# Projection matmul order across row halves, a shared transpose buffer for retention, and the layout of the small scratch pool

A Trainium2 kernel in Tile, reviewed for correctness before it was run.

## The reference

~~~python
import jax, jax.numpy as jnp
from jax import lax
import numpy as np
D_MODEL = 2048
BATCH = 1
SEQ = 256
DEPTH = 2
N_MIXERS = 2
N_RET_LAYERS = (DEPTH + 1) // 2
N_SWA_LAYERS = DEPTH // 2
RET_HEADS = 8
RET_QK_DIM = D_MODEL // RET_HEADS
RET_V_DIM = 2 * RET_QK_DIM
RET_VALUE_WIDTH = RET_HEADS * RET_V_DIM
RET_CHUNK = 128
RET_IN = 2 * RET_HEADS * RET_QK_DIM + 2 * RET_VALUE_WIDTH
SWA_HEAD_DIM = 64
SWA_HEADS = D_MODEL // SWA_HEAD_DIM
SWA_KV_HEADS = 4
SWA_GROUP = SWA_HEADS // SWA_KV_HEADS
SWA_WINDOW = 128
SWA_Q_WIDTH = SWA_HEADS * SWA_HEAD_DIM
SWA_KV_WIDTH = SWA_KV_HEADS * SWA_HEAD_DIM
SWA_IN = SWA_Q_WIDTH + 2 * SWA_KV_WIDTH
FFN_HIDDEN = ((-(-8 * D_MODEL // 3)) + 255) // 256 * 256
PLE_DIM = 256
NORM_EPS = 1e-6
kernel_name = "hybrid_retention_swa_sink_trunk"
def rmsnorm(x, gain):
    xf = x.astype(jnp.float32)
    inv = lax.rsqrt(jnp.mean(xf * xf, axis=-1, keepdims=True) + NORM_EPS)
    return (xf * inv * gain.astype(jnp.float32)).astype(x.dtype)
def retention_mixer(h, w_in, gn_gain, w_out):
    B, S, _ = h.shape
    H, DK, DV, C = RET_HEADS, RET_QK_DIM, RET_V_DIM, RET_CHUNK
    NC = S // C
    proj = h @ w_in
    q, k, v, g = jnp.split(proj, [H * DK, 2 * H * DK, 2 * H * DK + RET_VALUE_WIDTH], axis=-1)
    k = k * (DK ** -0.5)
    def to_chunks(t, d):
        return t.reshape(B, NC, C, H, d).transpose(1, 0, 3, 2, 4)
    qc, kc, vc = to_chunks(q, DK), to_chunks(k, DK), to_chunks(v, DV)
    log_g = jnp.log1p(-jnp.exp2(-5.0 - jnp.arange(H, dtype=jnp.float32)))
    pos = jnp.arange(C, dtype=jnp.float32)
    diff = pos[:, None] - pos[None, :]
    causal = diff >= 0
    decay_intra = jnp.where(causal, jnp.exp(log_g[:, None, None] * jnp.where(causal, diff, 0.0)), 0.0)
    q_decay = jnp.exp(log_g[:, None] * (pos + 1.0))[:, :, None]
    k_decay = jnp.exp(log_g[:, None] * (C - 1.0 - pos))[:, :, None]
    chunk_decay = jnp.exp(log_g * C)[:, None, None]
    dt = h.dtype
    decay_intra, q_decay, k_decay, chunk_decay = (a.astype(dt) for a in (decay_intra, q_decay, k_decay, chunk_decay))
    def step(state, inp):
        qb, kb, vb = inp
        scores = jnp.einsum('bhcd,bhmd->bhcm', qb, kb) * decay_intra
        o = jnp.einsum('bhcm,bhme->bhce', scores, vb) + jnp.einsum('bhcd,bhde->bhce', qb * q_decay, state)
        state = state * chunk_decay + jnp.einsum('bhcd,bhce->bhde', kb * k_decay, vb)
        return state, o
    state0 = jnp.zeros((B, H, DK, DV), dtype=dt)
    _, y = lax.scan(step, state0, (qc, kc, vc))
    y = y.transpose(1, 0, 3, 2, 4).reshape(B, S, H, DV)
    yf = y.astype(jnp.float32)
    mu = jnp.mean(yf, axis=-1, keepdims=True)
    var = jnp.mean(jnp.square(yf - mu), axis=-1, keepdims=True)
    yn = ((yf - mu) * lax.rsqrt(var + NORM_EPS) * gn_gain.astype(jnp.float32)).astype(dt)
    yn = yn.reshape(B, S, RET_VALUE_WIDTH)
    return (jax.nn.silu(g) * yn) @ w_out
def swa_mixer(h, w_in, sinks, w_out):
    B, S, _ = h.shape
    W, HKV, G, HD = SWA_WINDOW, SWA_KV_HEADS, SWA_GROUP, SWA_HEAD_DIM
    NB = S // W
    proj = h @ w_in
    q, k, v = jnp.split(proj, [SWA_Q_WIDTH, SWA_Q_WIDTH + SWA_KV_WIDTH], axis=-1)
    q = (q * (HD ** -0.5)).reshape(B, NB, W, HKV, G, HD)
    k = k.reshape(B, NB, W, HKV, HD)
    v = v.reshape(B, NB, W, HKV, HD)
    def band(t):
        prev = jnp.concatenate([jnp.zeros_like(t[:, :1]), t[:, :-1]], axis=1)
        return jnp.concatenate([prev, t], axis=2)
    kb_all = jnp.moveaxis(band(k), 1, 0)
    vb_all = jnp.moveaxis(band(v), 1, 0)
    qb_all = jnp.moveaxis(q, 1, 0)
    qi = jnp.arange(W)[:, None]
    kj = jnp.arange(2 * W)[None, :]
    rel = qi - kj + W
    in_window = (rel >= 0) & (rel < W)
    slopes = jnp.exp2(-8.0 * (jnp.arange(SWA_HEADS, dtype=jnp.float32) + 1.0) / SWA_HEADS).reshape(HKV, G)
    alibi = -slopes[:, :, None, None] * rel.astype(jnp.float32)
    sink = sinks.astype(jnp.float32).reshape(HKV, G)[None, :, :, None, None]
    def block_attn(args):
        qb, kb, vb, blk = args
        s = jnp.einsum('bqkgd,bskd->bkgqs', qb, kb).astype(jnp.float32) + alibi
        valid = in_window & ((kj >= W) | (blk > 0))
        s = jnp.where(valid, s, -jnp.inf)
        m = jnp.maximum(jnp.max(s, axis=-1, keepdims=True), sink)
        e = jnp.exp(s - m)
        probs = e / (jnp.sum(e, axis=-1, keepdims=True) + jnp.exp(sink - m))
        return jnp.einsum('bkgqs,bskd->bqkgd', probs.astype(vb.dtype), vb)
    o = lax.map(block_attn, (qb_all, kb_all, vb_all, jnp.arange(NB)))
    o = jnp.moveaxis(o, 0, 1).reshape(B, S, SWA_Q_WIDTH)
    return o @ w_out
def swiglu(h, w_in, w_out):
    gate, up = jnp.split(h @ w_in, 2, axis=-1)
    return (jax.nn.silu(gate) * up) @ w_out
def setup_inputs(seed: int = 0) -> dict:
    key = jax.random.key(seed)
    ks = jax.random.split(key, 16)
    f32 = jnp.float32
    def w(k, shape, fan_in, scale=1.0):
        return jax.random.normal(k, shape, f32) * (scale * fan_in ** -0.5)
    def gain(k, shape):
        return 1.0 + 0.02 * jax.random.normal(k, shape, f32)
    res_scale = (2.0 * DEPTH) ** -0.5
    return {
        "x": jax.random.normal(ks[0], (BATCH, SEQ, D_MODEL), f32),
        "p": jax.random.normal(ks[1], (DEPTH, BATCH, SEQ, PLE_DIM), f32),
        "norm_mix": gain(ks[2], (DEPTH, D_MODEL)),
        "norm_ffn": gain(ks[3], (DEPTH, D_MODEL)),
        "norm_ple": gain(ks[4], (DEPTH, D_MODEL)),
        "norm_final": gain(ks[5], (D_MODEL,)),
        "ret_w_in": w(ks[6], (N_RET_LAYERS, D_MODEL, RET_IN), D_MODEL),
        "ret_gn": gain(ks[7], (N_RET_LAYERS, RET_HEADS, RET_V_DIM)),
        "ret_w_out": w(ks[8], (N_RET_LAYERS, RET_VALUE_WIDTH, D_MODEL), RET_VALUE_WIDTH, res_scale),
        "swa_w_in": w(ks[9], (N_SWA_LAYERS, D_MODEL, SWA_IN), D_MODEL),
        "swa_sinks": 0.5 * jax.random.normal(ks[10], (N_SWA_LAYERS, SWA_HEADS), f32),
        "swa_w_out": w(ks[11], (N_SWA_LAYERS, SWA_Q_WIDTH, D_MODEL), SWA_Q_WIDTH, res_scale),
        "ffn_w_in": w(ks[12], (DEPTH, D_MODEL, 2 * FFN_HIDDEN), D_MODEL),
        "ffn_w_out": w(ks[13], (DEPTH, FFN_HIDDEN, D_MODEL), FFN_HIDDEN, res_scale),
        "ple_w_proj": w(ks[14], (DEPTH, PLE_DIM, D_MODEL), PLE_DIM, res_scale),
        "ple_w_gate": w(ks[15], (DEPTH, D_MODEL, D_MODEL), D_MODEL),
    }
def reference(x, p, norm_mix, norm_ffn, norm_ple, norm_final, ret_w_in, ret_gn, ret_w_out,
              swa_w_in, swa_sinks, swa_w_out, ffn_w_in, ffn_w_out, ple_w_proj, ple_w_gate):
    for i in range(DEPTH):
        h = rmsnorm(x, norm_mix[i])
        j = i // N_MIXERS
        if i % N_MIXERS == 0:
            x = x + retention_mixer(h, ret_w_in[j], ret_gn[j], ret_w_out[j])
        else:
            x = x + swa_mixer(h, swa_w_in[j], swa_sinks[j], swa_w_out[j])
        x = x + swiglu(rmsnorm(x, norm_ffn[i]), ffn_w_in[i], ffn_w_out[i])
        gate = jax.nn.sigmoid(rmsnorm(x, norm_ple[i]) @ ple_w_gate[i])
        x = x + gate * (p[i] @ ple_w_proj[i])
    return rmsnorm(x, norm_final)
_drawn_inputs = setup_inputs
def setup_inputs(seed=0):
    import zlib
    import numpy as np
    out = dict(_drawn_inputs(seed))
    spreads = {}
    factors = {'norm_mix': 4.372,
     'norm_ffn': 5.317,
     'norm_ple': 200.0,
     'norm_final': 20.674,
     'ret_gn': 8.0,
     'swa_sinks': 87.804}
    for name, (base, spread) in spreads.items():
        noise = np.random.default_rng([zlib.crc32(name.encode()), seed]).standard_normal(out[name].shape)
        drawn = base * np.exp(spread * noise) if base else spread * noise
        out[name] = __import__('jax').numpy.asarray(drawn.astype(out[name].dtype))
    for name, factor in factors.items():
        out[name] = (out[name] * factor).astype(out[name].dtype)
    return out
~~~

## The kernel before

This version passed the check below.

~~~python
from collections import deque
from contextlib import ExitStack
import numpy as np
import concourse.bass as bass
import concourse.tile as tile
from concourse import mybir
from concourse._compat import with_exitstack
from concourse.masks import make_identity
F32 = mybir.dt.float32
F32R = mybir.dt.float32r
BF16 = mybir.dt.bfloat16
AF = mybir.ActivationFunctionType
ALU = mybir.AluOpType
AX = mybir.AxisListType
P = 128
D = 2048
S = 256
NT = S // P
DEPTH = 2
EPS = 1e-6
KD = D // P
NW = 512
RH, RK, RV = 8, 256, 512
RET_OUT_K = RH * RV // P
SH, SD, SKV = 32, 64, 4
GH = SH // SKV
FF = 5632
FF_K = FF // P
PLE = 256
PLE_K = PLE // P
KU = 2
SQ = 32
STEP = 4
LOADS = 5
AHEAD = 3
class Lhs:
    def __init__(self, tiles=None):
        self.tiles = tiles
        self.ready = set()
    hi = property(lambda self: self.tiles[0])
    lo = property(lambda self: self.tiles[1])
class Chunk:
    def __init__(self, stage, done, pieces=None):
        self.stage, self.done = stage, done
        self.pieces = pieces or [(t, slice(0, NW)) for t in range(NT)]
        self.acc, self.left, self.begun = None, 0, False
class Unit:
    def __init__(self, chunk, src, kts, lhs):
        self.chunk, self.src, self.kts, self.lhs = chunk, src, kts, lhs
        self.w = None
class Stage:
    def __init__(self, open_):
        self.open_, self.units, self.pool = open_, [], None
    def linear(self, w, block, lhs, done, units=None, chunk=None):
        ch = chunk or Chunk(self, done)
        for u in units if units is not None else range(w.shape[1]):
            self.units.append(Unit(ch, w[block, u], range(KU * u, KU * u + KU), lhs))
            ch.left += 1
@with_exitstack
def tile_trunk(ctx, tc, ins, out):
    nc = tc.nc
    pool = ctx.enter_context(tc.tile_pool(name="persist", bufs=1))
    wraw = ctx.enter_context(tc.tile_pool(name="wraw", bufs=5))
    whi = ctx.enter_context(tc.tile_pool(name="whi", bufs=4))
    wlo = ctx.enter_context(tc.tile_pool(name="wlo", bufs=4))
    small = ctx.enter_context(tc.tile_pool(name="small", bufs=4))
    ps_acc = ctx.enter_context(tc.tile_pool(name="ps_acc", bufs=4, space=bass.MemoryType.PSUM))
    ps_tr = ctx.enter_context(tc.tile_pool(name="ps_tr", bufs=2, space=bass.MemoryType.PSUM))
    ps_at = ctx.enter_context(tc.tile_pool(name="ps_at", bufs=2, space=bass.MemoryType.PSUM))
    xs = pool.tile([P, NT, D], F32, name="xs")
    ident = pool.tile([P, P], F32, name="ident")
    gains = pool.tile([P, 3, DEPTH, KD], F32, name="gains")
    gn = pool.tile([P, RET_OUT_K], F32, name="gn")
    mhalf = pool.tile([P, 4], F32, name="mhalf")
    turned = ctx.enter_context(tc.tile_pool(name="turned", bufs=1))
    xT = [pool.tile([P, KD, S], F32R, name=n) for n in ("xTh", "xTl")]
    pT = [pool.tile([P, PLE_K, S], F32R, name=n) for n in ("pTh", "pTl")]
    side = deque()
    def step_side():
        for g in list(side):
            try:
                next(g)
            except StopIteration:
                side.remove(g)
    def need(lhs, kts):
        n = 0
        while not all(k in lhs.ready for k in kts):
            assert side and n < 100
            step_side()
            n += 1
    def load(u, pieces=1):
        raw = wraw.tile([P, KU, NW], F32, name="raw")
        n = KU // pieces
        u.parts = [slice(j, j + n) for j in range(0, KU, n)]
        for part in u.parts:
            nc.sync.dma_start(raw[:, part, :], u.src[:, part, :])
        u.w = raw
    def split_weights(u):
        raw = u.w
        hi = whi.tile([P, KU, NW], F32R, name="hi")
        lo = wlo.tile([P, KU, NW], F32R, name="lo")
        for part in u.parts:
            split(hi[:, part, :], lo[:, part, :], raw[:, part, :])
        u.w = (hi, lo)
    def multiply(u, which, left):
        ch = u.chunk
        need(u.lhs, u.kts)
        if ch.acc is None:
            ch.acc = []
            for n, (_, cols) in enumerate(ch.pieces):
                bank, name = (ps_acc, "acc") if n < NT else (ps_at, "at")
                ch.acc.append(bank.tile([P, NW], F32, name=name)[:, : cols.stop - cols.start])
        hi, lo = u.w
        for j, k in enumerate(u.kts):
            first = not ch.begun and j == 0
            last = left == 0 and j == KU - 1
            for n in which:
                t, cols = ch.pieces[n]
                sl = slice(t * P, (t + 1) * P)
                xh, xl = u.lhs.hi[:, k, sl], u.lhs.lo[:, k, sl]
                nc.tensor.matmul(ch.acc[n], xh, hi[:, j, cols], start=first, stop=False)
                nc.tensor.matmul(ch.acc[n], xh, lo[:, j, cols], start=False, stop=False)
                nc.tensor.matmul(ch.acc[n], xl, hi[:, j, cols], start=False, stop=last)
    def run(stages, begin):
        units = [(st, u) for st in stages for u in st.units]
        for n, (_, u) in enumerate(units[:LOADS]):
            if n < AHEAD:
                next(begin)
            load(u, 1 if n else KU)
            if n < AHEAD:
                split_weights(u)
        side.append(begin)
        now = None
        pools = ExitStack()
        last = [u for _, u in units[-AHEAD - 1 :]]
        assert len({id(u.chunk) for u in last}) == 1
        for i, (st, u) in enumerate(units):
            if st is not now:
                pools.close()
                st.open_(st, pools)
                now = st
            if i + LOADS < len(units):
                load(units[i + LOADS][1])
            if i + AHEAD < len(units):
                split_weights(units[i + AHEAD][1])
            if u is last[0]:
                break
            ch = u.chunk
            ch.left -= 1
            multiply(u, range(len(ch.pieces)), ch.left)
            ch.begun = True
            if ch.left == 0:
                g = ch.done(ch.acc)
                if g is not None:
                    side.append(g)
            step_side()
        ch = last[0].chunk
        for n, (t, cols) in enumerate(ch.pieces):
            for i, u in enumerate(last):
                multiply(u, [n], len(last) - 1 - i)
            ch.done(ch.acc[n], t, cols)
        pools.close()
    def split(hi, lo, src, scale=None):
        if scale is None:
            nc.scalar.activation(hi, src, AF.Copy)
            nc.vector.tensor_tensor(lo, src, hi.bitcast(F32), op=ALU.subtract)
        else:
            nc.scalar.activation(hi, src, AF.Copy, scale=scale)
            nc.vector.scalar_tensor_tensor(
                out=lo, in0=src, scalar=scale, in1=hi.bitcast(F32), op0=ALU.mult, op1=ALU.subtract
            )
    def transpose_pair(srcs):
        tr = ps_tr.tile([P, 2, S], F32, name="tr")
        for j, pair in enumerate(srcs):
            for t in range(NT):
                nc.tensor.transpose(tr[:, j, t * P : (t + 1) * P], pair[t], ident)
        return tr
    def transposes(dst, src):
        n = P // SQ
        src = src.rearrange("p t (k c f) -> p t k c f", c=n, f=SQ)
        dst = dst.rearrange("p k (t c f) -> p t k c f", c=n, f=SQ)
        for i in range(n * n):
            if i % STEP == 0:
                yield
            a, b = divmod(i, n)
            nc.vector.transpose(
                dst[b * SQ : (b + 1) * SQ, :, :, a, :], src[a * SQ : (a + 1) * SQ, :, :, b, :]
            )
    def blocks(src, i):
        return [[src(t)[:, b * P : (b + 1) * P] for t in range(NT)] for b in (2 * i, 2 * i + 1)]
    class Norm:
        def __init__(self, which, layer):
            self.gain = None if which is None else gains[:, which, layer, :]
            self.ss = self.inv = None
            self.lhs = Lhs(xT)
            self.seen = 0
        def chunk(self, c):
            if self.ss is None:
                self.ss = small.tile([P, NT, 4], F32, name="ss")
            for t in range(NT):
                sq = small.tile([P, NW], BF16, name="sq", bufs=2)
                nc.scalar.activation(
                    sq, xs[:, t, c * NW : (c + 1) * NW], AF.Square, accum_out=self.ss[:, t, c : c + 1]
                )
            self.seen += 1
            if self.seen == 4:
                v = small.tile([P, NT], F32, name="nv")
                nc.vector.reduce_sum(v, self.ss, axis=AX.X)
                nc.vector.tensor_scalar(out=v, in0=v, scalar1=1.0 / D, scalar2=EPS, op0=ALU.mult, op1=ALU.add)
                self.inv = small.tile([P, NT], F32, name="inv")
                nc.gpsimd.tensor_tensor(self.inv, v, mhalf[:, :NT], op=ALU.pow)
        def places(self, c, src):
            for j in range(4):
                if j % 2 == 0:
                    yield
                self.place(4 * c + j, src[:, j, :])
        def place(self, k, src):
            split(self.lhs.hi[:, k, :], self.lhs.lo[:, k, :], src, self.gain[:, k : k + 1])
            self.lhs.ready.add(k)
    def residual(stage, norm, c):
        def done(acc):
            for t in range(NT):
                xc = xs[:, t, c * NW : (c + 1) * NW]
                nc.vector.tensor_tensor(xc, xc, acc[t], op=ALU.add)
            norm.chunk(c)
            def later():
                xt = turned.tile([P, 4, S], F32, name="xt")
                yield from transposes(xt, xs[:, :, c * NW : (c + 1) * NW])
                yield from norm.places(c, xt)
            return later()
        return done
    def retention(norm, next_norm, w_in, w_out):
        yl = Lhs()
        def opened(st, pools):
            st.pool = pools.enter_context(tc.tile_pool(name="ret", bufs=2, reuse_waits="tile"))
            yl.tiles = [st.pool.tile([P, RET_OUT_K, S], F32R, name=n, bufs=1) for n in ("yTh", "yTl")]
        stage = Stage(opened)
        def head(h):
            st = {}
            def qk_done(acc):
                rp = stage.pool
                dec = rp.tile([P, S], F32, name="dec")
                nc.sync.dma_start(dec, ins["decay"][:, h, :])
                qk = rp.tile([P, NT, NW], F32, name="qk", bufs=1)
                for t in range(NT):
                    nc.scalar.activation(qk[:, t, :], acc[t], AF.Copy, scale=norm.inv[:, t : t + 1])
                def later():
                    qkT = rp.tile([P, 4, S], F32, name="qkT", bufs=1)
                    yield from transposes(qkT, qk)
                    yield
                    sc = ps_at.tile([P, NW], F32, name="at")
                    for d in range(2):
                        nc.tensor.matmul(sc[:, 0:S], qkT[:, 2 + d, 0:P], qkT[:, d, :], start=d == 0, stop=d == 1)
                    for d in range(2):
                        nc.tensor.matmul(
                            sc[:, S : S + P], qkT[:, 2 + d, P:S], qkT[:, d, P:S], start=d == 0, stop=d == 1
                        )
                    pr = rp.tile([P, S + P], F32, name="pr", bufs=1)
                    nc.vector.tensor_tensor(pr[:, 0:S], sc[:, 0:S], dec, op=ALU.mult)
                    nc.vector.tensor_tensor(pr[:, S : S + P], sc[:, S : S + P], dec[:, 0:P], op=ALU.mult)
                    st["pr"] = [rp.tile([P, S + P], F32R, name=n, bufs=1) for n in ("prh", "prl")]
                    split(*st["pr"], pr)
                return later()
            def v_done(acc):
                rp = stage.pool
                v = [rp.tile([P, NT, NW], F32R, name=n, bufs=1) for n in ("vh", "vl")]
                for t in range(NT):
                    split(v[0][:, t, :], v[1][:, t, :], acc[t], norm.inv[:, t : t + 1])
                def later():
                    st["on"] = []
                    for t in range(NT):
                        yield
                        o = ps_at.tile([P, NW], F32, name="at")
                        for m in range(t + 1):
                            sl = slice(t * P, (t + 1) * P) if m == 0 else slice(S, S + P)
                            ph, pl = (x[:, sl] for x in st["pr"])
                            nc.tensor.matmul(o, ph, v[0][:, m, :], start=m == 0, stop=False)
                            nc.tensor.matmul(o, ph, v[1][:, m, :], start=False, stop=False)
                            nc.tensor.matmul(o, pl, v[0][:, m, :], start=False, stop=m == t)
                        stt = small.tile([P, 6], F32, name="bst")
                        nc.vector.bn_stats(stt, o)
                        mv = small.tile([P, 2], F32, name="mv")
                        nc.vector.bn_aggr(mv, stt)
                        ve = small.tile([P, 1], F32, name="ve")
                        nc.vector.tensor_scalar_add(ve, mv[:, 1:2], EPS)
                        rs = small.tile([P, 1], F32, name="rs")
                        nc.gpsimd.tensor_tensor(rs, ve, mhalf[:, 0:1], op=ALU.pow)
                        on = rp.tile([P, NW], F32, name="on")
                        nc.vector.tensor_scalar(
                            out=on, in0=o, scalar1=mv[:, 0:1], scalar2=rs, op0=ALU.subtract, op1=ALU.mult
                        )
                        st["on"].append(on)
                return later()
            def g_done(acc):
                y = stage.pool.tile([P, NT, NW], F32, name="y", bufs=1)
                for t in range(NT):
                    nc.scalar.activation(y[:, t, :], acc[t], AF.Silu, scale=norm.inv[:, t : t + 1])
                    nc.vector.tensor_tensor(y[:, t, :], y[:, t, :], st["on"][t], op=ALU.mult)
                def later():
                    yT = turned.tile([P, 4, S], F32, name="xt")
                    yield from transposes(yT, y)
                    for j in range(4):
                        if j % 2 == 0:
                            yield
                        k = 4 * h + j
                        split(yl.hi[:, k, :], yl.lo[:, k, :], yT[:, j, :], gn[:, k : k + 1])
                        yl.ready.add(k)
                return later()
            for n, done in enumerate((qk_done, v_done, g_done)):
                stage.linear(w_in, 3 * h + n, norm.lhs, done)
        for h in range(RH):
            head(h)
        for c in range(4):
            stage.linear(w_out, c, yl, residual(stage, next_norm, c))
        return stage
    def swa(norm, next_norm, w_in, w_out):
        ol = Lhs()
        st = {}
        def opened(stage, pools):
            sp = stage.pool = pools.enter_context(tc.tile_pool(name="swa", bufs=1, reuse_waits="tile"))
            ol.tiles = [sp.tile([P, KD, S], F32R, name=n) for n in ("oTh", "oTl")]
            st["rel"] = rel = sp.tile([P, 3 * P], F32, name="rel")
            nc.sync.dma_start(rel, ins["rel"])
            st["sink"] = sink = sp.tile([P, SH], F32, name="sink")
            nc.sync.dma_start(sink, ins["sinks"].to_broadcast([P, SH]))
        stage = Stage(opened)
        def kv_done(acc):
            sp = stage.pool
            kT = st["kT"] = sp.tile([P, SKV, S], F32, name="kT")
            v = st["v"] = sp.tile([P, NT, SKV * SD], F32, name="vs")
            kd = sp.tile([P, NT, SKV, 2, SD], F32, name="kd")
            inv8 = st["inv8"] = sp.tile([P, NT], F32, name="inv8")
            nc.vector.tensor_scalar_mul(inv8, norm.inv, SD**-0.5)
            for t in range(NT):
                src = acc[t][:, 0 : SKV * SD].rearrange("p (j d) -> p j d", d=SD)
                for e in range(2):
                    nc.scalar.activation(kd[:, t, :, e, :], src, AF.Copy, scale=norm.inv[:, t : t + 1])
                nc.scalar.activation(
                    v[:, t, :], acc[t][:, SKV * SD : 2 * SKV * SD], AF.Copy, scale=norm.inv[:, t : t + 1]
                )
            def later():
                for i in range(2):
                    yield
                    tr = transpose_pair(blocks(lambda t: kd[:, t].rearrange("p j e d -> p (j e d)"), i))
                    nc.vector.tensor_copy(kT[:, 2 * i : 2 * i + 2, :], tr)
            return later()
        def q_done_of(j):
            def q_done(acc):
                sp, kT, v, rel = stage.pool, st["kT"], st["v"], st["rel"]
                q = sp.tile([P, NT, NW], F32, name="q")
                for t in range(NT):
                    nc.scalar.activation(q[:, t, :], acc[t], AF.Copy, scale=st["inv8"][:, t : t + 1])
                qT = sp.tile([P, 4, S], F32, name="qT")
                sc = sp.tile([P, GH, 3, P], F32, name="sc")
                pT = sp.tile([P, 3, 2, 4, P], F32, name="pT")
                def block(h, b):
                    blk = sc[:, h, 0:1, :] if b == 0 else sc[:, h, 1:3, :]
                    return blk.rearrange("p a b -> p (a b)")
                def scores(i):
                    ats = [ps_at.tile([P, 3 * P], F32, name="at") for _ in range(2)]
                    for b in range(2):
                        for e in range(2):
                            sl = slice(e * SD, (e + 1) * SD)
                            nc.tensor.matmul(
                                ats[e][:, 0:P] if b == 0 else ats[e][:, P : 3 * P],
                                qT[sl, i, b * P : (b + 1) * P],
                                kT[sl, j, 0 : (b + 1) * P],
                                start=True,
                                stop=True,
                            )
                    hs = slice(2 * i, 2 * i + 2)
                    for e in range(2):
                        h = 2 * i + e
                        nc.vector.scalar_tensor_tensor(
                            out=sc[:, h].rearrange("p a b -> p (a b)"),
                            in0=rel,
                            scalar=-(2.0 ** (-8.0 * (j * GH + h + 1.0) / SH)),
                            in1=ats[e],
                            op0=ALU.mult,
                            op1=ALU.add,
                        )
                    mx = small.tile([P, 2, 3], F32, name="mx")
                    nc.vector.reduce_max(mx, sc[:, hs], axis=AX.X)
                    sk = st["sink"][:, j * GH + 2 * i : j * GH + 2 * i + 2]
                    nc.vector.tensor_tensor(mx[:, :, 1], mx[:, :, 1], mx[:, :, 2], op=ALU.max)
                    mm = small.tile([P, 2, 2], F32, name="mm")
                    es = small.tile([P, 2, 2], F32, name="es")
                    for b in range(2):
                        nc.vector.tensor_tensor(mm[:, b, :], mx[:, :, b], sk, op=ALU.max)
                        nc.vector.tensor_tensor(es[:, b, :], sk, mm[:, b, :], op=ALU.subtract)
                    nm = small.tile([P, 2, 2], F32, name="nm")
                    nc.vector.tensor_scalar_mul(nm, mm, -1.0)
                    den = small.tile([P, 2, 2], F32, name="den")
                    for e in range(2):
                        for b in range(2):
                            blk = block(2 * i + e, b)
                            nc.scalar.activation(
                                blk, blk, AF.Exp, bias=nm[:, b, e : e + 1], accum_out=den[:, b, e : e + 1]
                            )
                    nc.scalar.activation(es, es, AF.Exp)
                    return den, es
                def normalise(i, den, es):
                    nc.vector.tensor_tensor(den, den, es, op=ALU.add)
                    rd = small.tile([P, 2, 2], F32, name="rd")
                    nc.vector.reciprocal(rd, den)
                    for e in range(2):
                        for b in range(2):
                            blk = block(2 * i + e, b)
                            nc.vector.tensor_scalar_mul(blk, blk, rd[:, b, e : e + 1])
                def transpose_probs(i):
                    for e in range(2):
                        tr = ps_tr.tile([P, 3, P], F32, name="tr")
                        for b in range(3):
                            nc.tensor.transpose(tr[:, b, :], sc[:, 2 * i + e, b, :], ident)
                        if e:
                            nc.scalar.copy(pT[:, :, e, i, :], tr)
                        else:
                            nc.vector.tensor_copy(pT[:, :, e, i, :], tr)
                def later():
                    for i in range(2):
                        yield
                        tr = transpose_pair(blocks(lambda t: q[:, t, :], i))
                        nc.vector.tensor_copy(qT[:, 2 * i : 2 * i + 2, :], tr)
                    for i in range(4):
                        yield
                        part = scores(i)
                        yield
                        if i:
                            transpose_probs(i - 1)
                        normalise(i, *part)
                    yield
                    yield
                    transpose_probs(3)
                    yield
                    for b in range(2):
                        o = ps_at.tile([P, 4, P], F32, name="at")
                        for e in range(2):
                            for m in range(b + 1):
                                nc.tensor.matmul(
                                    o[e * SD : (e + 1) * SD, :, :],
                                    v[:, m, j * SD : (j + 1) * SD],
                                    pT[:, 0 if b == 0 else 1 + m, e, :, :],
                                    start=m == 0,
                                    stop=m == b,
                                )
                        ks, sl = slice(4 * j, 4 * j + 4), slice(b * P, (b + 1) * P)
                        split(ol.hi[:, ks, sl], ol.lo[:, ks, sl], o)
                    ol.ready.update(range(4 * j, 4 * j + 4))
                return later()
            return q_done
        stage.linear(w_in, SKV, norm.lhs, kv_done)
        for j in range(SKV):
            stage.linear(w_in, j, norm.lhs, q_done_of(j))
        n = KD // KU
        first = [Chunk(stage, residual(stage, next_norm, c)) for c in range(2)]
        for units in (range(0, n - 2), range(n - 2, n)):
            for c in range(2):
                stage.linear(w_out, c, ol, None, units, first[c])
        for c in range(2, 4):
            stage.linear(w_out, c, ol, residual(stage, next_norm, c))
        return stage
    def ffn(layer, norm, next_norm):
        hl = Lhs()
        def opened(stage, pools):
            fp = stage.pool = pools.enter_context(tc.tile_pool(name="ffn", bufs=1, reuse_waits="tile"))
            hl.tiles = [fp.tile([P, FF_K, S], F32R, name=n) for n in ("hTh", "hTl")]
            pt = turned.tile([P, 4, S], F32, name="xt")[:, 0:PLE_K, :]
            nc.sync.dma_start(pt, ins["pT"][layer])
            def later():
                for _ in range(3):
                    yield
                split(*pT, pt)
            side.append(later())
        stage = Stage(opened)
        def pair(j):
            st = []
            def gate_done(acc):
                h = stage.pool.tile([P, NT, NW], F32, name="h")
                for t in range(NT):
                    nc.scalar.activation(h[:, t, :], acc[t], AF.Silu, scale=norm.inv[:, t : t + 1])
                st.append(h)
            def up_done(acc):
                h = st[0]
                for t in range(NT):
                    nc.vector.scalar_tensor_tensor(
                        out=h[:, t, :],
                        in0=acc[t],
                        scalar=norm.inv[:, t : t + 1],
                        in1=h[:, t, :],
                        op0=ALU.mult,
                        op1=ALU.mult,
                    )
                def later():
                    hT = turned.tile([P, 4, S], F32, name="xt")
                    yield from transposes(hT, h)
                    for i in range(0, 4, 2):
                        yield
                        ks = slice(4 * j + i, 4 * j + i + 2)
                        split(hl.hi[:, ks, :], hl.lo[:, ks, :], hT[:, i : i + 2, :])
                        hl.ready.update(range(ks.start, ks.stop))
                return later()
            stage.linear(ins["ffn_w_in"][layer], j, norm.lhs, gate_done)
            stage.linear(ins["ffn_w_in"][layer], FF // NW + j, norm.lhs, up_done)
        for j in range(FF // NW):
            pair(j)
        for c in range(4):
            stage.linear(ins["ffn_w_out"][layer], c, hl, residual(stage, next_norm, c))
        return stage
    def ple(layer, norm, next_norm, final):
        st = {}
        pl = Lhs(pT)
        pl.ready.update(range(PLE_K))
        def opened(stage, pools):
            gp = stage.pool = pools.enter_context(tc.tile_pool(name="ple", bufs=4, reuse_waits="tile"))
            if final:
                st["fin"] = gp.tile([P, D], F32, name="fin", bufs=1)
                nc.sync.dma_start(st["fin"], ins["norm_final"].to_broadcast([P, D]))
        stage = Stage(opened)
        def pair(c):
            sl = slice(c * NW, (c + 1) * NW)
            gates = []
            def gate_done(acc):
                for t in range(NT):
                    s = stage.pool.tile([P, NW], F32, name="s")
                    nc.scalar.activation(s, acc[t], AF.Sigmoid, scale=norm.inv[:, t : t + 1])
                    gates.append(s)
                if c < 3:
                    return None
                def later():
                    for b, xt in enumerate(st["xt"]):
                        yield from next_norm.places(b, xt)
                return later()
            def add(t, s, proj):
                nc.vector.tensor_tensor(s, s, proj, op=ALU.mult)
                nc.vector.tensor_tensor(xs[:, t, sl], xs[:, t, sl], s, op=ALU.add)
            def proj_done(acc):
                for t in range(NT):
                    add(t, gates[t], acc[t])
                next_norm.chunk(c)
                if final:
                    for t in range(NT):
                        nc.vector.tensor_tensor(xs[:, t, sl], xs[:, t, sl], st["fin"][:, sl], op=ALU.mult)
                    return None
                def later():
                    xt = (turned if c == 3 else stage.pool).tile([P, 4, S], F32, name="xt", bufs=1 if c == 3 else 3)
                    if c < 3:
                        st.setdefault("xt", []).append(xt)
                    yield from transposes(xt, xs[:, :, sl])
                    if c == 3:
                        yield from next_norm.places(c, xt)
                return later()
            def proj_first(acc):
                st["proj"] = acc
                rest = st["rest"] = small.tile([P, NT], F32, name="rest")
                nc.vector.reduce_sum(rest, next_norm.ss[:, :, 0:3], axis=AX.X)
                nc.vector.tensor_scalar(
                    out=rest, in0=rest, scalar1=1.0 / D, scalar2=EPS, op0=ALU.mult, op1=ALU.add
                )
            def gate_last(acc, t, cols):
                fin, rest, row = st["fin"], st["rest"], xs[:, t, :]
                xc = row[:, c * NW + cols.start : c * NW + cols.stop]
                s = stage.pool.tile([P, NW], F32, name="s")[:, cols]
                nc.scalar.activation(s, acc, AF.Sigmoid, scale=norm.inv[:, t : t + 1])
                nc.vector.tensor_tensor(s, s, st["proj"][t][:, cols], op=ALU.mult)
                nc.vector.tensor_tensor(s, xc, s, op=ALU.add)
                sq = small.tile([P, NW], BF16, name="sq", bufs=2)
                ss = small.tile([P, 1], F32, name="ssl")
                nc.scalar.activation(sq[:, cols], s, AF.Square, accum_out=ss)
                nc.vector.tensor_tensor(xc, s, fin[:, c * NW + cols.start : c * NW + cols.stop], op=ALU.mult)
                nc.vector.tensor_scalar(
                    out=rest[:, t : t + 1], in0=ss, scalar1=1.0 / D, scalar2=rest[:, t : t + 1], op0=ALU.mult, op1=ALU.add
                )
                if cols.stop < NW:
                    return
                iv = small.tile([P, 1], F32, name="ivl")
                nc.gpsimd.tensor_tensor(iv, rest[:, t : t + 1], mhalf[:, 0:1], op=ALU.pow)
                for n in range(2):
                    for b, scalar in ((n, True), (2 + n, False)):
                        part = row[:, b * NW : (b + 1) * NW]
                        if scalar:
                            nc.scalar.activation(part, part, AF.Copy, scale=iv)
                        else:
                            nc.vector.tensor_scalar_mul(part, part, iv)
                        nc.sync.dma_start(out[t * P : (t + 1) * P, b * NW : (b + 1) * NW], part)
            gate_w, proj_w = ins["ple_w_gate"][layer], ins["ple_w_proj"][layer]
            if final and c == 3:
                stage.linear(proj_w, c, pl, proj_first)
                pieces = [(0, slice(0, NW)), (1, slice(0, NW // 2)), (1, slice(NW // 2, NW))]
                stage.linear(gate_w, c, norm.lhs, None, chunk=Chunk(stage, gate_last, pieces))
            else:
                stage.linear(gate_w, c, norm.lhs, gate_done)
                stage.linear(proj_w, c, pl, proj_done)
        for c in range(4):
            pair(c)
        return stage
    norms = [Norm(w, layer) for layer in range(DEPTH) for w in range(3)] + [Norm(None, 0)]
    stages = [
        retention(norms[0], norms[1], ins["ret_w_in"], ins["ret_w_out"]),
        ffn(0, norms[1], norms[2]),
        ple(0, norms[2], norms[3], False),
        swa(norms[3], norms[4], ins["swa_w_in"], ins["swa_w_out"]),
        ffn(1, norms[4], norms[5]),
        ple(1, norms[5], norms[6], True),
    ]
    nc.scalar.dma_start(gains, ins["gains"])
    nc.vector.memset(mhalf, -0.5)
    warm = small.tile([P, 4], F32, name="warm", bufs=1)
    nc.scalar.activation(warm, mhalf, AF.Copy)
    def load_x():
        for b in range(KD // KU):
            x0 = wraw.tile([P, KU, NW], F32, name="raw")[:, :, 0:S]
            nc.sync.dma_start(x0, ins["xT"][:, KU * b : KU * b + KU, :])
            for j in range(KU):
                norms[0].place(KU * b + j, x0[:, j, :])
            if b == AHEAD - 1:
                make_identity(nc, ident)
                nc.scalar.dma_start(gn, ins["gn"])
            c = b - KD // KU + 4
            if c >= 0:
                nc.sync.dma_start(
                    xs[:, :, c * NW : (c + 1) * NW],
                    ins["x"][:, c * NW : (c + 1) * NW].rearrange("(t p) d -> p t d", p=P),
                )
                norms[0].chunk(c)
            yield
    run(stages, load_x())
def _constants():
    h = np.arange(RH, dtype=np.float64)
    log_g = np.log1p(-np.exp2(-5.0 - h))
    m = np.arange(P)[:, None]
    c = np.arange(S)[None, :]
    diff = (c - m)[:, None, :]
    decay = np.where(diff >= 0, np.exp(log_g[None, :, None] * np.maximum(diff, 0)), 0.0) * RK**-0.5
    q = np.arange(P)[:, None]
    s = np.arange(P)[None, :]
    big = 1e35
    own = np.where(q >= s, q - s, big)
    prev = np.where(s > q, q - s + P, big)
    rel = np.concatenate([own, prev, own], axis=1)
    return decay.astype(np.float32), rel.astype(np.float32)
def _units(w):
    k, n = w.shape
    return w.reshape(k // (KU * P), KU, P, n // NW, NW).transpose(3, 0, 2, 1, 4)
def _heads(w):
    q, k, v, g = np.split(w, [RH * RK, 2 * RH * RK, 2 * RH * RK + RH * RV], axis=1)
    parts = [a.reshape(D, RH, -1) for a in (q, k, v, g)]
    return np.concatenate(parts, axis=2).reshape(D, -1)
def kernel(**inputs):
    import concourse.bacc as bacc
    from concourse.bass_utils import run_bass_kernel_spmd
    a = {k: np.asarray(v) for k, v in inputs.items()}
    def cols(g):
        return g.reshape(*g.shape[:-1], -1, P)
    gains = np.stack([cols(a["norm_mix"]), cols(a["norm_ffn"]), cols(a["norm_ple"])])
    decay, rel = _constants()
    x = a["x"].reshape(S, D)
    arrays = {
        "x": x,
        "xT": x.T.reshape(KD, P, S).transpose(1, 0, 2),
        "pT": a["p"].reshape(DEPTH, S, PLE_K, P).transpose(0, 3, 2, 1),
        "gains": gains.transpose(3, 0, 1, 2),
        "gn": a["ret_gn"].reshape(RET_OUT_K, P).T,
        "norm_final": a["norm_final"].reshape(1, D),
        "sinks": a["swa_sinks"].reshape(1, SH),
        "ret_w_in": _units(_heads(a["ret_w_in"][0])),
        "ret_w_out": _units(a["ret_w_out"][0]),
        "swa_w_in": _units(a["swa_w_in"][0]),
        "swa_w_out": _units(a["swa_w_out"][0]),
        "ffn_w_in": np.stack([_units(w) for w in a["ffn_w_in"]]),
        "ffn_w_out": np.stack([_units(w) for w in a["ffn_w_out"]]),
        "ple_w_proj": np.stack([_units(w) for w in a["ple_w_proj"]]),
        "ple_w_gate": np.stack([_units(w) for w in a["ple_w_gate"]]),
        "decay": decay,
        "rel": rel,
    }
    nc = bacc.Bacc("TRN2", target_bir_lowering=False, num_devices=1)
    feed, ins = {}, {}
    for name, v in arrays.items():
        v = np.ascontiguousarray(v)
        feed[f"in_{name}"] = v
        ins[name] = nc.dram_tensor(f"in_{name}", v.shape, mybir.dt.from_np(v.dtype), kind="ExternalInput").ap()
    out = nc.dram_tensor("out", (S, D), F32, kind="ExternalOutput").ap()
    with tile.TileContext(nc) as tc:
        tile_trunk(tc, ins, out)
    r = run_bass_kernel_spmd(nc, [feed], core_ids=[0])
    return r.results[0]["out"].reshape(1, S, D)
~~~

## The change

The inner multiply now goes product by product instead of row half by row half. Both halves use the high weight part first, and the low part, which the vector engine produces last, is needed only at the end of each K step. Retention's transposed queries and keys move from the stage pool into the one-buffer `turned` pool that other transposes already use, which frees 4 KiB per partition in the fullest stage. A 56-element pad tile shifts what is allocated behind it.

~~~diff
--- before.py
+++ after.py
@@ -72,8 +72,9 @@
     gains = pool.tile([P, 3, DEPTH, KD], F32, name="gains")
     gn = pool.tile([P, RET_OUT_K], F32, name="gn")
     mhalf = pool.tile([P, 4], F32, name="mhalf")
     turned = ctx.enter_context(tc.tile_pool(name="turned", bufs=1))
+    turned.tile([P, 56], F32, name="pad")
     xT = [pool.tile([P, KD, S], F32R, name=n) for n in ("xTh", "xTl")]
     pT = [pool.tile([P, PLE_K, S], F32R, name=n) for n in ("pTh", "pTl")]
     side = deque()
     def step_side():
@@ -113,15 +114,19 @@
         hi, lo = u.w
         for j, k in enumerate(u.kts):
             first = not ch.begun and j == 0
             last = left == 0 and j == KU - 1
-            for n in which:
-                t, cols = ch.pieces[n]
-                sl = slice(t * P, (t + 1) * P)
-                xh, xl = u.lhs.hi[:, k, sl], u.lhs.lo[:, k, sl]
-                nc.tensor.matmul(ch.acc[n], xh, hi[:, j, cols], start=first, stop=False)
-                nc.tensor.matmul(ch.acc[n], xh, lo[:, j, cols], start=False, stop=False)
-                nc.tensor.matmul(ch.acc[n], xl, hi[:, j, cols], start=False, stop=last)
+            products = [(u.lhs.hi, hi), (u.lhs.lo, hi), (u.lhs.hi, lo)]
+            for i, (x, w) in enumerate(products):
+                for n in which:
+                    t, cols = ch.pieces[n]
+                    nc.tensor.matmul(
+                        ch.acc[n],
+                        x[:, k, t * P : (t + 1) * P],
+                        w[:, j, cols],
+                        start=first and i == 0,
+                        stop=last and i == len(products) - 1,
+                    )
     def run(stages, begin):
         units = [(st, u) for st in stages for u in st.units]
         for n, (_, u) in enumerate(units[:LOADS]):
             if n < AHEAD:
@@ -244,9 +249,9 @@
                 qk = rp.tile([P, NT, NW], F32, name="qk", bufs=1)
                 for t in range(NT):
                     nc.scalar.activation(qk[:, t, :], acc[t], AF.Copy, scale=norm.inv[:, t : t + 1])
                 def later():
-                    qkT = rp.tile([P, 4, S], F32, name="qkT", bufs=1)
+                    qkT = turned.tile([P, 4, S], F32, name="xt")
                     yield from transposes(qkT, qk)
                     yield
                     sc = ps_at.tile([P, NW], F32, name="at")
                     for d in range(2):
~~~

## The check

The check is the build for the chip, then a run in the instruction-level simulator with its race detector on. The run must end, and the outputs must be finite and agree with the reference within bounds. The ways it can end:

A. it passes
B. a data race: two accesses to the same memory (SBUF, PSUM or DRAM) that nothing orders, a PSUM bank conflict among them
C. a semaphore race: a wait that different increments can meet, or an increment or clear that is not ordered with a wait and can change what the wait sees
D. deadlock or hang: instructions wait on each other for ever, whether the build finds the cycle, the simulator stops, or the run times out
E. NaN or inf turns up in an output or on the way
F. wrong values: finite, but they differ from the reference by more than the check allows
G. a read of memory that was never written or still holds another tile's data, or an access out of bounds
H. the build refuses the kernel: no space, an operand or instruction that the hardware rules do not allow, or a check of the builder such as low-precision accumulation
I. the chip stops the program with an error

## The review, before the run

**PSUM accumulation.** `multiply` now interleaves the groups of all `n in which`. A start matmul clears the written-bits of its whole 2 KiB bank on the quadrants it writes (the Trainium skill, PSUM), so two open groups that each open with a start on the same quadrants must not share a bank.
- Pieces 0 and 1 each take a full `[P, NW]` F32 tile from `ps_acc`, which is one bank each. The third piece of the last chunk takes its own tile from `ps_at`. The pools use 4 + 2 + 2 = 8 banks.
- `start=first and i == 0` fires once per piece, on `j == 0` of the first unit.
- `stop=last and i == len(products) - 1` fires once per piece, on the final product.
- `ch.begun` is still set after the whole call, so every piece of the first unit sees `first`.
- In the closing loop each call passes `[n]` with `len(last) - 1 - i`. The last unit gives `left == 0`, and `begun` is already true from the chunk's first four units.

**Products.** The old set was xh·hi, xh·lo, xl·hi. The new list `(u.lhs.hi, hi), (u.lhs.lo, hi), (u.lhs.hi, lo)` holds the same three. Slices and dtypes are unchanged, and `i`, `x`, `w` are locals that hide nothing used later. Only the fp32 summation order moves, which is rounding level even with the 200-fold PLE gain.

**Weight slots.** All three products of a unit still sit in one `multiply` call. `whi` and `wlo` with 4 buffers therefore cover `AHEAD` = 3 plus the unit in use, and the four units held at the end.

**The single `xt` slot.** This is the place with the most to lose, because `qkT` and `yT` now share one buffer.
- `g_done`'s generator takes its first step in the iteration of g's eighth unit. `transposes` yields at 0, 4, 8 and 12, so its writes fall in steps 2 to 5. The splits fall in steps 6 and 7, after units 5 and 6 of the next head's qk chunk.
- The next `qk_done` runs at unit 8 of that chunk, so `yT` has been read completely before the next `qkT` exists.
- `qkT` is written in steps 2 to 5 and read by the score matmuls in step 6, after unit 5 of the v chunk. `yT` of the same head comes only after all eight g units.
- The extra steps made by `need` affect only head 0, where `load_x` is the sole side job, and `w_out`. In `w_out`, k = 28 to 31 is first wanted at unit 14, long after step 7.
- The slot order is qkT(0), yT(0), qkT(1), and so on. Each release depends only on earlier work: scores on PE for `qkT`, splits on ACT and DVE for `yT`. There is no cycle.
- The `pt` load and the residual's `xt` keep their former order at the FFN opening.

**Layout.** `qkT` has the same `[P, 4, S]` F32 shape as `xt`. `turned` stays open across stages, so no retention tile outlives its pool.

**Space.** The base is about 116.1 KB per partition with the pad.
- Retention held 96,768 bytes and now holds 92,672.
- FFN holds 94,208 and becomes the peak, at about 210.3 KB.
- The former peak was retention at about 212.7 KB, which built. The usable size is about 208 KiB (the Trainium skill, SBUF). The 224 bytes therefore fit.

**Pad tile.** `turned.tile([P, 56], F32, name="pad")` is never written or read. A tile takes its slot at its first write, so it has no accessor to order and nothing can read its NaN fill. It only enlarges the pool. Its 224 bytes plus a 32-byte `mhalf` slot make 256, so later addresses remain 4-byte aligned. This line deserves the least trust: the code holds no other tile without an access, so nothing here proves that the builder accepts one.

**Races.** Reads and writes of `qkT` go through ordinary tile accesses, so the score matmuls and the next slot owner are ordered by tracked dependencies. No hand-written semaphore exists anywhere in the kernel.

Chances: A 90%, B 1%, C 0.5%, D 3%, E 0.5%, F 1.5%, G 1%, H 2%, I 0.5%.

Forecast: A

## The result

The version passed the check. It also gave the right result on a Trainium2 chip.

## Which parts matter

Each of these was run through the same check:

- the change without its part at lines 76 to 76 (from `xT = [pool.tile([P, KD, S], F32R, name=n) for n in ("xTh", "xTl")]`) of the kernel before: passed the check
- the change without its part at lines 117 to 123 (from `for n in which:`) of the kernel before: passed the check
- the change without its part at lines 248 to 248 (from `qkT = rp.tile([P, 4, S], F32, name="qkT", bufs=1)`) of the kernel before: passed the check

## Why

The change has three separable parts: a regrouped inner product, a moved buffer and an unused pad tile. With any one part left out, the version passed, so the other two pass this check without it. No run shows one part covering for a fault in another.

**Regrouped products.** Each accumulator must get one opening matmul and the same three products as before.
- `start=first and i == 0` limits the opening to product 0 of `j == 0` in the chunk's first call. `ch.begun` is set only after that call, so every piece in `which` opens once.
- `stop=last and i == len(products) - 1` closes each piece on its final product.
- Had `start` been only `first`, products 1 and 2 of the first K step would each have cleared the written-bits again. On the chip the earlier products would have been overwritten and finite wrong values would have followed (not run).

The pieces are open together and each opens with its own start, so they must not share a bank. `bank.tile([P, NW], F32, name=name)` takes a full 2 KiB bank per piece even when only half its columns are used. If both half-width pieces had been cut from one tile, the second piece's opening would have erased the first piece's bits (not run). The old order was exposed in the same way, since it also switched pieces between K steps.

The weight tiles keep their reach. All three products sit in one `multiply` call, so `hi` and `lo` are last read in the call where they were last read before.

**One slot for `qkT` and `yT`.** `turned` has `bufs=1`, and `name="xt"` gives both the same tag. In code order for head h:
- `qkT(h)` is written in steps 2 to 5 of its generator and read by the score matmuls in step 6, which runs after unit 5 of the v chunk.
- `yT(h)` is first written after unit 1 of the chunk that follows g. It waits for those score matmuls, which stand earlier in the code. It also needs their result through `pr`, `on` and `y`.
- `yT(h)` is split in steps 6 and 7, after units 5 and 6 of that following chunk.
- `qkT(h+1)` is first written after unit 1 of the next v chunk. It waits for those splits, which again stand earlier.

Every waiter is later in the code than its holder, and no holder needs work from its waiter. The splits write `yTh` and `yTl`, which hold all 32 K blocks for the whole stage and share their tags with no other tile.

A slip would be to read `qkT` in an instruction that also needs `yT`. The slot could then not be released before `yT` had to be written, and the build would meet a cycle (not run).

**Pad tile.** `turned.tile([P, 56], F32, name="pad")` is neither written nor read, so no access needs ordering. The passing runs show that the builder accepts such a tile. With the pad kept and `qkT` back in the stage pool, the kernel still passed, so the space freed by the move is not what makes the pad fit. With the pad removed, the rest passed too, so correctness does not depend on the pad.

**Not settled.** No run shows whether the pad occupies bytes. No run gives a time, so the gain from using `lo` last is not shown. The space totals in the review are hand sums that no tool message confirms.

## On a chip

A simulator pass leaves open the chip's own relative engine speeds. The Trainium skill's PSUM page says the written-bits in PSUM persist between kernels, and the code opens each accumulator with a start matmul. The result on a Trainium2 chip was right, though no repeated runs are shown.

## The review in hindsight

The forecast was right. The step that decided it was "`qkT` is written in steps 2 to 5 and read by the score matmuls in step 6", set beside the steps of `yT`. That count puts every `qkT` and `yT` that holds the single slot ahead of its waiter.

Some reasoning was loose without harm. "The extra steps made by `need` affect only head 0, where `load_x` is the sole side job, and `w_out`" was not counted. Three blocks are placed before the loop and one more after each unit, so unit n of head 0 finds its block ready and `need` makes no extra step there. In `w_out`, k = 28 to 31 are ready after the sixth unit and first wanted by the fifteenth, so it makes none there either.

The alignment remark ends right, but its sum with "a 32-byte `mhalf` slot" is not needed, because 224 bytes is already a multiple of 4. "It only enlarges the pool" was assumed, and no run confirms it.

The line called least trustworthy, the unaccessed pad, turned out to be accepted by the builder.

## What to carry to other kernels

When a buffer moves into a one-slot shared tag, list the first write and last read of every tile of that tag in code order. Check that each holder's last read needs nothing from the waiter. When matmuls of several accumulators that each open with a start on the same quadrants are interleaved, check that each has its own PSUM bank, one start on its first product and one stop on its last.
